# A change to a kernel

A Trainium2 kernel in Tile. Each change is traced through the code before it is run; then its result is given, and at the end why.

## The inputs

From the reference program:

~~~python
D_MODEL = 1024
BATCH = 1
SEQ = 512
DEPTH = 2
CHUNK = 64
N_MIXERS = 2
POOL_WINDOWS = (2, 4, 8, 16)
POOL_GROUPS = len(POOL_WINDOWS)
POOL_GW = D_MODEL // POOL_GROUPS
N_HEADS = 16
HEAD_DIM = D_MODEL // N_HEADS
LEFT_CHUNKS = 8
BAND_CHUNKS = LEFT_CHUNKS + 1
BAND = BAND_CHUNKS * CHUNK
REL_CLIP = 256
D_FF = 2816
CONV_W = 3
N_A = (DEPTH + 1) // 2
N_B = DEPTH // 2
EPS = 1e-6
kernel_name = "hybrid_pool_chunkattn_convffn"
_drawn_inputs = setup_inputs
def setup_inputs(seed: int = 0) -> dict:
    key = jax.random.key(seed)
    ks = jax.random.split(key, 16)
    f32 = jnp.float32
    D, F = D_MODEL, D_FF
    nrm = lambda k, shape, s: jax.random.normal(k, shape, f32) * s
    return {
        "x": nrm(ks[0], (BATCH, SEQ, D), 1.0),
        "mix_norm": 1.0 + nrm(ks[1], (DEPTH, D), 0.02),
        "ffn_norm": 1.0 + nrm(ks[2], (DEPTH, D), 0.02),
        "pool_w": nrm(ks[3], (N_A, POOL_GROUPS, POOL_GW, POOL_GW), POOL_GW ** -0.5),
        "pool_b": nrm(ks[4], (N_A, D), 0.02),
        "pool_scale": 1.0 + nrm(ks[5], (N_A, D), 0.1),
        "attn_wqkv": nrm(ks[6], (N_B, D, 3 * D), D ** -0.5),
        "attn_q_norm": 1.0 + nrm(ks[7], (N_B, HEAD_DIM), 0.02),
        "attn_k_norm": 1.0 + nrm(ks[8], (N_B, HEAD_DIM), 0.02),
        "attn_rel_bias": nrm(ks[9], (N_B, N_HEADS, 2 * REL_CLIP + 1), 0.1),
        "attn_wo": nrm(ks[10], (N_B, D, D), D ** -0.5),
        "ffn_w_gate": nrm(ks[11], (DEPTH, D, F), D ** -0.5),
        "ffn_w_val": nrm(ks[12], (DEPTH, D, F), D ** -0.5),
        "ffn_conv_w": nrm(ks[13], (DEPTH, CONV_W, F), CONV_W ** -0.5),
        "ffn_conv_b": nrm(ks[14], (DEPTH, F), 0.02),
        "ffn_w_out": nrm(ks[15], (DEPTH, F, D), F ** -0.5),
    }
def setup_inputs(seed=0):
    import zlib
    import numpy as np
    out = dict(_drawn_inputs(seed))
    spreads = {}
    factors = {'mix_norm': 3.529,
     'ffn_norm': 3.197,
     'pool_b': 2.811,
     'attn_q_norm': 8.0,
     'attn_k_norm': 8.0,
     'attn_rel_bias': 6.862,
     'ffn_conv_b': 4.829}
    for name, (base, spread) in spreads.items():
        noise = np.random.default_rng([zlib.crc32(name.encode()), seed]).standard_normal(out[name].shape)
        drawn = base * np.exp(spread * noise) if base else spread * noise
        out[name] = __import__('jax').numpy.asarray(drawn.astype(out[name].dtype))
    for name, factor in factors.items():
        out[name] = (out[name] * factor).astype(out[name].dtype)
    return out
~~~

## The kernel

This version passes the check below.

~~~python
from contextlib import ExitStack
import concourse.bass as bass
import concourse.tile as tile
from concourse import mybir
from concourse._compat import with_exitstack
from concourse.masks import make_identity
F32 = mybir.dt.float32
F32R = mybir.dt.float32r
AF = mybir.ActivationFunctionType
OP = mybir.AluOpType
PSUM = bass.MemoryType.PSUM
P = 128
S = 512
D = 1024
KD = D // P
F = 2816
NF = F // P
H = 16
HD = 64
NPAIR = H // 2
TT = S // P
WINDOWS = (2, 4, 8, 16)
PADW = 16
BANDW = P + PADW
EPS = 1e-6
CLIP = 256
RLEN = 639
NEG = -1e30
LAG = 2
BB = 2
AB = 3
HALF = S // 2
GROUPS = ((0, 6), (12, 5))
ONDVE = (1, 2, 3)
WARM = 24
BANKS = {"PQ": 2, "SS": 4}
C_MIXN = (0, 8)
C_FFNN = (16, 24)
C_PB, C_PS = 32, 40
C_CW = (48, 48 + 4 * NF)
C_QN = 48 + 8 * NF
C_KN = C_QN + 1
NCOL = C_KN + 1
@with_exitstack
def trunk(ctx: ExitStack, tc: tile.TileContext, xt, xT, cols, band, edge, poolw, gv, wout, wqk, wv, wo, rel, out):
    nc = tc.nc
    consts = ctx.enter_context(tc.tile_pool(name="consts", bufs=1))
    wp = ctx.enter_context(tc.tile_pool(name="wp", bufs=3))
    act = ctx.enter_context(tc.tile_pool(name="act", bufs=1))
    tmp = ctx.enter_context(tc.tile_pool(name="tmp", bufs=1))
    dram = ctx.enter_context(tc.tile_pool(name="dram", bufs=1, space=bass.MemoryType.DRAM))
    ps = ctx.enter_context(tc.tile_pool(name="ps", bufs=1, space=PSUM))
    X = [act.tile([P, S], F32, name=f"X{k}") for k in range(KD)]
    set1 = [act.tile([P, S], F32R, name=f"one{k}") for k in range(2 * KD)]
    set2 = [act.tile([P, S], F32R, name=f"two{k}") for k in range(2 * KD)]
    def psum(tag, name, bufs=2):
        return ps.tile([P, S], F32, name=name, tag=tag, bufs=bufs)
    def g_tile(name):
        return tmp.tile([P, S], F32, name=name, tag="g", bufs=6)
    def split(raw, hi, lo, eng=None):
        nc.scalar.activation(hi, raw, AF.Copy)
        (eng or nc.vector).tensor_sub(lo, raw, hi.bitcast(F32))
    def split_scaled(src, scale, hi, lo):
        nc.scalar.activation(hi, src, AF.Copy, scale=scale)
        nc.vector.scalar_tensor_tensor(lo, src, scale, hi.bitcast(F32), op0=OP.mult, op1=OP.subtract)
    def load_split(src, n, name, pool=None, eng=None):
        raw = wp.tile([P, 1024], F32, name=f"{name}_r", tag="wr")
        if pool:
            hi, lo = (pool.tile([P, n], F32R, name=f"{name}_{c}") for c in "hl")
        else:
            hi, lo = (wp.tile([P, 1024], F32R, name=f"{name}_{c}", tag=f"w{c}", bufs=2) for c in "hl")
        nc.sync.dma_start(raw[:, :n] if len(src.shape) == 2 else raw.rearrange("p (a b) -> p a b", a=src.shape[1]), src)
        split(raw[:, :n], hi[:, :n], lo[:, :n], eng)
        return hi, lo
    def mm3(o, sh, sl, mh, ml, first, last):
        yield nc.tensor.matmul(o, sh, mh, start=first, stop=False)
        yield nc.tensor.matmul(o, sh, ml, start=False, stop=False)
        yield nc.tensor.matmul(o, sl, mh, start=False, stop=last)
    def run(steps):
        for _ in steps:
            pass
    def rsqrt(a, y, t):
        nc.scalar.activation(t, a, AF.Ln)
        nc.scalar.activation(y, t, AF.Exp, scale=-0.5)
        nc.vector.scalar_tensor_tensor(t, y, -0.5, y, op0=OP.mult, op1=OP.mult)
        nc.vector.tensor_mul(t, t, a)
        nc.vector.scalar_tensor_tensor(y, t, 1.5, y, op0=OP.add, op1=OP.mult)
    def small(name, n, tag="nw"):
        return tmp.tile([P, n], F32, name=name, tag=f"{tag}{n}", bufs=4)
    def sumsq(k, acc, name):
        sq = g_tile(f"{name}_sq{k}") if k else acc
        nc.scalar.activation(sq, X[k], AF.Square)
        if k:
            nc.gpsimd.tensor_add(acc, acc, sq)
    def frame_rstd(acc, name):
        st = psum("P", f"{name}_st")
        for t in range(TT):
            nc.tensor.matmul(st[:, t:t + 1], acc[:, t * P:(t + 1) * P], ones, start=True, stop=True)
        a, y, t_ = (small(f"{name}_{c}", TT) for c in "ayt")
        nc.vector.tensor_scalar(a, st[:, :TT], 1.0 / D, EPS, op0=OP.mult, op1=OP.add)
        rsqrt(a, y, t_)
        return y
    def on_all(y, name):
        rb = psum("S", f"{name}_rb", 4)
        for t in range(TT):
            nc.tensor.transpose(rb[:, t * P:(t + 1) * P], y[:, t:t + 1].to_broadcast([P, P]), ident)
        R = big.tile([P, S], F32, name=f"{name}_R", tag="R")
        nc.vector.tensor_copy(R, rb)
        return R
    def acc_tile(name):
        return big.tile([P, S], F32, name=f"{name}_acc", tag="R")
    def first_weights(l, pool=None):
        return [load_split(gv[l, 0, i], 1024, f"gv{l}_0_{i}", pool, nc.gpsimd if i and l else None) for i in range(2)]
    with tc.tile_pool(name="start", bufs=1) as sp:
        nc.scalar.preload_act_table_set("natural_log_exp_and_others")
        XT = [sp.tile([P, D], F32, name=f"xt{t}") for t in range(TT)]
        for t in range(TT):
            nc.sync.dma_start(XT[t], xt[t])
        col = consts.tile([P, NCOL], F32, name="col")
        edg = consts.tile([PADW, 4, PADW], F32, name="edg")
        bd = sp.tile([P, 4, BANDW], F32, name="bd")
        nc.scalar.dma_start(bd, band)
        nc.scalar.dma_start(edg, edge)
        nc.scalar.dma_start(col, cols)
        ones = consts.tile([P, 1], F32, name="ones")
        nc.vector.memset(ones, 1.0)
        ident = consts.tile([P, P], F32, name="ident")
        make_identity(nc, ident)
        warm = psum("S", "warm", 4)
        for i in range(WARM):
            nc.tensor.matmul(warm[:, :P], ident, ident, start=True, stop=True)
        bdr = [sp.tile([P, S], F32R, name=f"bdr{g}") for g in range(4)]
        for g in range(4):
            nc.gpsimd.memset(bdr[g][:, :P].bitcast(F32), 0.0)
            nc.gpsimd.memset(bdr[g][:, P + BANDW:].bitcast(F32), 0.0)
        for g in range(4):
            nc.gpsimd.tensor_copy(bdr[g][:, P:P + BANDW], bd[:, g, :])
        h0 = sp.tile([PADW, D], F32, name="h0")
        rs0 = []
        for half in range(2):
            ss, a, y, t_ = (small(f"n0{half}_{c}", 2) for c in "sayt")
            junk = [sp.tile([P, D], mybir.dt.bfloat16, name=f"junk{half}_{c}", tag=f"junk{c}") for c in range(2)]
            t = 2 * half
            nc.scalar.activation(junk[0], XT[t], AF.Square, accum_out=ss[:, 0:1])
            nc.vector.tensor_tensor_reduce(out=junk[1], in0=XT[t + 1], in1=XT[t + 1], scale=1.0, scalar=0.0,
                                           op0=OP.mult, op1=OP.add, accum_out=ss[:, 1:2])
            nc.vector.tensor_scalar(a, ss, 1.0 / D, EPS, op0=OP.mult, op1=OP.add)
            rsqrt(a, y, t_)
            rs0.append(y)
        nc.gpsimd.tensor_mul(h0, XT[0][:PADW], rs0[0][:PADW, 0:1].to_broadcast([PADW, D]))
        for b in range(2):
            for t in range(TT):
                i = 2 * t + b
                split_scaled(XT[t][:, b * S:(b + 1) * S], rs0[t // 2][:, t % 2:t % 2 + 1], set2[i], set2[KD + i])
        pw = []
        for g in range(4):
            nc.sync.dma_start(X[2 * g], xT[:, 2 * g, :])
            nc.sync.dma_start(X[2 * g + 1], xT[:, 2 * g + 1, :])
            pw.append(load_split(poolw[:, g, :], 512, f"pw{g}", sp))
        first = first_weights(0)
        bs = consts.tile([P, KD], F32, name="bs")
        nc.gpsimd.tensor_mul(bs, col[:, C_PB:C_PB + KD], col[:, C_PS:C_PS + KD])
        for k in range(KD):
            nc.gpsimd.tensor_add(X[k], X[k], bs[:, k:k + 1].to_broadcast([P, S]))
        for k0 in (0, 4):
            o = {k: psum("S", f"y{k}", 4) if k0 else psum("PQ"[k % 2], f"y{k}") for k in range(k0, k0 + 4)}
            for u0, ts in ((0, (0, 1)), (2, (1, 2, 3))):
                for k in o:
                    f = slice(k % 4 * P, (k % 4 + 1) * P)
                    oc = o[k][:, u0 * P:(u0 + 2) * P]
                    for part in (0, KD):
                        for t in ts:
                            m = bdr[k // 2][:, (1 + u0 - t) * P:(3 + u0 - t) * P]
                            nc.tensor.matmul(oc, set2[part + 2 * t + k // 4][:, f], m, start=part + t == ts[0],
                                             stop=part > 0 and t == ts[-1] and u0 > 0)
                    if u0 == 0:
                        nc.tensor.matmul(o[k][:, :PADW], h0[:, k * P:(k + 1) * P], edg[:, k // 2, :], start=False, stop=True)
                    else:
                        split_scaled(o[k], col[:, C_MIXN[0] + k:C_MIXN[0] + k + 1], set1[k], set1[KD + k])
        for g in range(4):
            hi, lo = (w[:, :512].rearrange("p (c d) -> p c d", c=2) for w in pw[g])
            for j in range(2):
                k = 2 * g + j
                o = psum("PQ"[k % 2], f"po{k}")
                for c in range(2):
                    s = slice(j * P, (j + 1) * P)
                    run(mm3(o, hi[:, c, s], lo[:, c, s], set1[2 * g + c], set1[KD + 2 * g + c], c == 0, c == 1))
                nc.vector.scalar_tensor_tensor(X[k], o, col[:, C_PS + k:C_PS + k + 1], X[k], op0=OP.mult, op1=OP.add)
        rdram = dram.tile([H, RLEN], F32, name="rdram")
        rs = sp.tile([H, RLEN], F32, name="rs")
        nc.scalar.dma_start(rs[:, :384], rel[:, CLIP + 1 - P:])
        nc.gpsimd.tensor_scalar(rs[:, :384], rs[:, :384], -1.0, None, op0=OP.mult)
        nc.gpsimd.tensor_copy(rs[:, 384:], rs[:, 383:384].to_broadcast([H, RLEN - 384]))
        nc.gpsimd.dma_start(rdram, rs)
        gq = consts.tile([P, 2], F32, name="gq")
        nc.gpsimd.tensor_scalar(gq[:, 0:1], col[:, C_QN:C_QN + 1], -0.125, None, op0=OP.mult)
        nc.gpsimd.tensor_copy(gq[:, 1:2], col[:, C_KN:C_KN + 1])
    def prepare(XS, c, name):
        acc = acc_tile(name)
        for k in range(KD):
            split_scaled(X[k], col[:, c + k:c + k + 1], XS[k], XS[KD + k])
        for k in range(KD):
            sumsq(k, acc, name)
        return acc
    def ffn(l, first, pool):
        XS, free = (set1, set2) if l == 0 else (set2, set1)
        acc = prepare(XS, C_FFNN[l], f"f{l}")
        R = None
        def hidden(f):
            nonlocal R
            pgv = []
            for i in range(2):
                hi, lo = load_split(gv[l, f, i], 1024, f"gv{l}_{f}_{i}") if f else first[i]
                o = psum("PQ"[i], f"gv{l}_{f}_{i}")
                for k in range(KD):
                    s = slice(k * P, (k + 1) * P)
                    run(mm3(o, hi[:, s], lo[:, s], XS[k], XS[KD + k], k == 0, k == KD - 1))
                pgv.append(o)
            if f == 0:
                R = on_all(frame_rstd(acc, f"f{l}"), f"f{l}")
            pg, pv = pgv
            cw = [col[:, C_CW[l] + 4 * f + j:C_CW[l] + 4 * f + j + 1] for j in range(4)]
            a = pool.tile([P, 2 + S], F32, name=f"a{f}", tag="a", bufs=2)
            c = g_tile(f"c{f}")
            s_ = g_tile(f"s{f}")
            u = g_tile(f"u{f}")
            nc.gpsimd.memset(a[:, :2], 0.0)
            nc.vector.tensor_mul(a[:, 2:], pg, R)
            nc.scalar.activation(c, a[:, 2:], AF.Identity, scale=cw[2], bias=cw[3])
            nc.vector.scalar_tensor_tensor(c, a[:, 1:1 + S], cw[1], c, op0=OP.mult, op1=OP.add)
            nc.vector.scalar_tensor_tensor(c, a[:, 0:S], cw[0], c, op0=OP.mult, op1=OP.add)
            silu = nc.scalar.activation(s_, c, AF.Silu)
            if l == 0 and f == NF - 1:
                with tc.issue_after(silu.ins):
                    nc.scalar.preload_act_table_set("natural_log_exp_and_others")
            nc.gpsimd.tensor_mul(s_, s_, R)
            nc.vector.tensor_mul(u, pv, s_)
            return u
        slots = [free[:KD], free[KD:]]
        for c in range(2):
            old = [w[c][:, h * S:(h + 1) * S] for w in first for h in range(2)] if l else []
            slots[c] = slots[c] + [pool.tile([P, S], F32R, name=f"u{c}{j}") for j in range(21 - KD - len(old))] + old
        def forms(i, u0, u1):
            (b11, b12), (b21, b22) = ((u[:, :HALF], u[:, HALF:]) for u in (u0, u1))
            t12, t34 = g_tile(f"t12_{i}"), g_tile(f"t34_{i}")
            t1, t2, t3, t4 = t12[:, :HALF], t12[:, HALF:], t34[:, :HALF], t34[:, HALF:]
            nc.vector.tensor_sub(t1, b12, b11)
            nc.vector.tensor_sub(t2, b22, t1)
            nc.vector.tensor_sub(t3, b22, b12)
            nc.vector.tensor_sub(t4, b21, t2)
            where = {}
            for j, (raw, names) in enumerate(((u1, ("b21", "b22")), (t12, ("t1", "t2")), (t34, ("t3", "t4")))):
                hi, lo = (slots[c][3 * i + j] for c in range(2))
                split(raw, hi, lo)
                for q, name in enumerate(names):
                    where[name] = tuple(x[:, q * HALF:(q + 1) * HALF] for x in (hi, lo))
            fs = slice(i % 2 * HALF, (i % 2 + 1) * HALF)
            hi, lo = (slots[c][18 + i // 2][:, fs] for c in range(2))
            split(b11, hi, lo)
            where["b11"] = hi, lo
            return where
        def project(b, m, fm):
            n = m * P
            for dp in range(KD // 2):
                A = {}
                for j, ij in enumerate((3, 2, 0, 1)):
                    A[ij] = t = (wp.tile([P, 1024], F32, name=f"A{ij}", tag="wr") if j % 2 == 0 else
                                 pool.tile([P, 6 * P], F32, name=f"A{ij}", tag="ar", bufs=2))
                    nc.sync.dma_start(t[:, :n], wout[l, dp, :, (2 * b + ij * m) * P:(2 * b + (ij + 1) * m) * P])
                def total(eng, op, x, y, name):
                    t = pool.tile([P, 6 * P], F32, name=name, tag="as", bufs=AB)
                    eng.tensor_tensor(t[:, :n], x[:, :n], y[:, :n], op=op)
                    return t
                d0, d1 = X[2 * dp], X[2 * dp + 1]
                d00, d01, d10, d11 = d0[:, :HALF], d0[:, HALF:], d1[:, :HALF], d1[:, HALF:]
                banks = iter("PQSPQSS")
                def product(w, name):
                    if name in ("t2", "t1", "b22"):
                        hi, lo = (pool.tile([P, 6 * P], F32R, name=f"{name}_{c}", tag=f"b{c}", bufs=BB) for c in "hl")
                    else:
                        hi, lo = (wp.tile([P, 1024], F32R, name=f"{name}_{c}", tag=f"w{c}", bufs=2) for c in "hl")
                    split(w[:, :n], hi[:, :n], lo[:, :n])
                    tag = next(banks)
                    o = psum(tag, f"st_{name}", 4 if tag == "S" else 2)[:, :HALF]
                    for i in range(m):
                        s = slice(i * P, (i + 1) * P)
                        run(mm3(o, hi[:, s], lo[:, s], *fm[i][name], i == 0, i == m - 1))
                    return o
                def add(eng, into, o):
                    eng.tensor_add(into, into, o)
                s1 = total(nc.gpsimd, OP.add, A[2], A[3], "s1")
                s2 = total(nc.vector, OP.subtract, s1, A[0], "s2")
                s3 = total(nc.gpsimd, OP.subtract, A[0], A[2], "s3")
                p1 = product(A[0], "b11")
                add(nc.vector, d00, p1)
                p6 = product(s2, "t2")
                u23 = g_tile("u23")
                u2, u3 = u23[:, :HALF], u23[:, HALF:]
                nc.scalar.activation(u3, p1, AF.Copy)
                nc.vector.tensor_add(u2, u3, p6)
                add(nc.gpsimd, d01, u2)
                p7 = product(s3, "t3")
                nc.vector.tensor_add(u3, u2, p7)
                both = d1.rearrange("p (h t) -> p h t", h=2)
                nc.gpsimd.tensor_add(both, both, u3[:, None, :].to_broadcast([P, 2, HALF]))
                p5 = product(s1, "t1")
                add(nc.vector, d01, p5)
                add(nc.vector, d11, p5)
                s4 = total(nc.vector, OP.subtract, A[1], s2, "s4")
                add(nc.vector, d00, product(A[1], "b21"))
                add(nc.vector, d01, product(s4, "b22"))
                add(nc.vector, d10, product(A[3], "t4"))
                if l == 1 and b + 2 * m == NF:
                    for d in (2 * dp, 2 * dp + 1):
                        for fs in (slice(HALF, S), slice(0, HALF)):
                            nc.sync.dma_start(out[d * P:(d + 1) * P, fs], X[d][:, fs])
        for b, m in GROUPS:
            fm = []
            for i in range(m):
                u0 = hidden(b + i)
                u1 = hidden(b + m + i)
                fm.append(forms(i, u0, u1))
            project(b, m, fm)
    def attention():
        XS = set1
        acc = prepare(XS, C_MIXN[1], "n1")
        O2 = [big.tile([P, S], F32, name=f"o2_{p}") for p in range(NPAIR)]
        PT = [[[big.tile([P, 2, 2 * m + 2, P], F32R, name=f"pt{b}{m}{c}") for c in "hl"] for m in range(2)]
              for b in range(2)]
        for b in range(2):
            for m in range(2):
                for c in range(2):
                    nc.gpsimd.memset(PT[b][m][c][:, 0, 2 * m + 1, :].bitcast(F32), 0.0)
        V = {}
        def products(ov, w, name, at_six=None):
            for kk in range(4):
                hi, lo = load_split(w[kk], 1024, f"{name}_{kk}")
                for c in range(2):
                    k = 2 * kk + c
                    s = slice(c * S, (c + 1) * S)
                    for t in range(TT):
                        q = slice(t * P, (t + 1) * P)
                        yield from mm3(ov[t], XS[k][:, q], XS[KD + k][:, q], hi[:, s], lo[:, s], k == 0, k == KD - 1)
                if kk == 2 and at_six:
                    at_six()
        def project(c, banks="PQ"):
            nonlocal rcol
            ov = [psum(banks[t // 2], f"qk{c}_{t}", BANKS[banks]) for t in range(TT)]
            yield from products(ov, wqk[c], f"wqk{c}", (lambda: keep(range(4))) if c == 3 else None)
            if c == 0:
                rcol = frame_rstd(acc, "n1")
                nc.vector.scalar_tensor_tensor(r2, rcol, 1.0 / HD, rcol, op0=OP.mult, op1=OP.mult)
            ss, a, y, t_ = (small(f"qk{c}_{v}", 8 * TT) for v in "sayt")
            s3, a3, y3 = (v.rearrange("p (t h) -> p t h", t=TT) for v in (ss, a, y))
            for t in range(TT):
                Z[c, t] = z = big.tile([P, 8, HD], F32, name=f"z{c}_{t}", tag="z", bufs=4)
                sq = g_tile(f"zs{c}_{t}")
                nc.scalar.activation(sq, ov[t], AF.Square)
                nc.scalar.activation(z.rearrange("p h d -> p (h d)"), ov[t], AF.Copy)
                nc.vector.tensor_reduce(s3[:, t, :], sq.rearrange("p (h d) -> p h d", d=HD), axis=mybir.AxisListType.X, op=OP.add)
            nc.vector.tensor_mul(a3, s3, r2[:, :, None].to_broadcast([P, TT, 8]))
            nc.vector.tensor_scalar(a, a, EPS, None, op0=OP.add)
            rsqrt(a, y, t_)
            nc.vector.tensor_mul(y3, y3, rcol[:, :, None].to_broadcast([P, TT, 8]))
            for t in range(TT):
                nc.gpsimd.tensor_mul(Z[c, t], Z[c, t], y3[:, t, :, None].to_broadcast([P, 8, HD]))
        def values(half, banks):
            ov = [psum(banks[t // 2], f"v{half}_{t}", BANKS[banks]) for t in range(TT)]
            yield from products(ov, wv[half], f"wv{half}")
            for t in range(TT):
                for hh in range(2):
                    V[t, 2 * half + hh] = vt = set2[(t * 2 + half) * 2 + hh].rearrange("p (h a d) -> p h a d", h=4, a=2)
                    v4 = ov[t][:, hh * 256:(hh + 1) * 256].rearrange("p (h d) -> p h d", d=HD)
                    for e in range(2):
                        split_scaled(v4[:, e::2, :], rcol[:, t:t + 1], vt[:, e::2, e, :], vt[:, e::2, 1 - e, :])
        def output(ps_):
            p0, p1 = ps_[0], ps_[-1] + 1
            n = (p1 - p0) * P
            for d in range(KD):
                nd = D // n
                if d % nd == 0:
                    hi, lo = load_split(wo[d:d + nd, :, p0 * P:p1 * P].rearrange("d p m -> p d m"), D, f"wo{d}_{p0}")
                o = psum("PQ"[d % 2], f"wo{d}_{p0}")
                for p in ps_:
                    s = slice(d % nd * n + (p - p0) * P, d % nd * n + (p - p0 + 1) * P)
                    yield from mm3(o, hi[:, s], lo[:, s], XS[p], XS[KD + p], p == p0, p == p1 - 1)
                nc.vector.tensor_add(X[d], o, X[d])
        def keep(ps_):
            for p in ps_:
                split(O2[p], XS[p], XS[KD + p])
        def outputs():
            yield from output(range(4))
            keep((4, 5))
            yield from output((4, 5))
        def channel_major(p, i):
            zt = psum("S", f"zt{p}_{i}", 4)
            for t in range(TT):
                j = 4 * i + 2 * (p % 2)
                nc.tensor.transpose(zt[:, t * P:(t + 1) * P], Z[p // 2, t][:, j:j + 2, :].rearrange("p h d -> p (h d)"), ident)
            zh = big.tile([P, S], F32R, name=f"zh{p}_{i}", tag="zqk", bufs=8)
            zl = big.tile([P, S], F32R, name=f"zl{p}_{i}", tag="zqk", bufs=8)
            split_scaled(zt, gq[:, i:i + 1], zh, zl)
            QK[p, i] = zh, zl
        def scores(h, t):
            p, e = divmod(h, 2)
            (qh, ql), (kh, kl) = QK[p, 0], QK[p, 1]
            hs = slice(e * HD, (e + 1) * HD)
            if t == 0:
                BT[h] = B = big.tile([P, S], F32, name=f"B{h}", tag="B", bufs=2)
                base = rdram[h, :]
                nc.gpsimd.dma_start(B, bass.AP(tensor=base.tensor, offset=base.offset, ap=[[1, P], [1, S]]))
                nc.gpsimd.memset(B[:HD, :HD], -NEG)
            n = (t + 1) * P
            nw = max(n, 256)
            sc = psum("S", f"sc{h}_{t}", 4)
            run(mm3(sc[:, :nw], qh[hs, t * P:n], ql[hs, t * P:n], kh[hs, :nw], kl[hs, :nw], True, True))
            SM[h, t] = s_ = big.tile([P, S], F32, name=f"sb{h}_{t}", tag="sb", bufs=4)
            mx = tmp.tile([P, 3], F32, name=f"mx{h}_{t}", tag="mx", bufs=4)
            nc.vector.tensor_tensor_reduce(out=s_[:, :n], in0=sc[:, :n], in1=BT[h][:, :n][:, ::-1], scale=1.0,
                                           scalar=3e38, op0=OP.add, op1=OP.min, accum_out=mx[:, 0:1])
            nc.scalar.activation(s_[:, :n], s_[:, :n], AF.Exp, scale=-1.0, bias=mx[:, 0:1], accum_out=mx[:, 1:2])
            nc.vector.reciprocal(mx[:, 2:3], mx[:, 1:2])
            if t in ONDVE:
                nc.vector.tensor_scalar(s_[:, :n], s_[:, :n], mx[:, 2:3], None, op0=OP.mult)
            else:
                nc.scalar.activation(s_[:, :n], s_[:, :n], AF.Copy, scale=mx[:, 2:3])
        def turn(h, t):
            n = (t + 1) * P
            s_ = SM.pop((h, t))
            tp = psum("S", f"tp{h}_{t}", 4)
            for j in range(t + 1):
                nc.tensor.transpose(tp[:, j * P:(j + 1) * P], s_[:, j * P:(j + 1) * P], ident)
            ph, pl = (x[:, t % 2, :t + 1, :].rearrange("p j q -> p (j q)") for x in PT[h % 2][t // 2])
            split(tp[:, :n], ph, pl)
        def mix(h, m):
            p, e = divmod(h, 2)
            hs = slice(e * HD, (e + 1) * HD)
            fs = slice(256 * m, 256 * (m + 1))
            oo = psum("S", f"oo{h}_{m}", 4)
            for j in range(2 * m + 2):
                vv = V[j, h // 4][:, h % 4].rearrange("p a d -> p (a d)")
                for c in range(2):
                    nc.tensor.matmul(oo[:, :256], vv, PT[e][m][c][:, :, j, :],
                                     start=j == 0 and c == 0, stop=j == 2 * m + 1 and c == 1)
            ob = g_tile(f"ob{h}_{m}")
            other = slice(HD - e * HD, 2 * HD - e * HD)
            nc.scalar.activation(ob[hs, :256], oo[other, :256], AF.Copy)
            nc.vector.tensor_add(O2[p][hs, fs], oo[hs, :256], ob[hs, :256])
        Z, QK, BT, SM = {}, {}, {}, {}
        rcol, r2 = None, small("r2", TT)
        run(project(0, "SS"))
        run(values(0, "PQ"))
        for i in range(2):
            channel_major(0, i)
        run(values(1, "SS"))
        tiles_ = [(h, t) for h in range(H) for t in range(TT)]
        nb = len(tiles_)
        fillers = [(project(1), 96, -3, 8), (project(2), 96, 8, 24), (project(3), 96, 24, 40), (outputs(), 144, 40, nb + LAG + 6)]
        with tc.manual_schedule(engines={mybir.EngineType.PE}):
            cur, done = 0, 0
            def fill(upto):
                nonlocal cur, done
                while cur < len(fillers):
                    g, n, a, b = fillers[cur]
                    due = n * (upto - a) / (b - a)
                    while done < min(due, n):
                        next(g)
                        done += 1
                    if upto < b:
                        return
                    run(g)
                    cur, done = cur + 1, 0
            fill(0)
            for i in range(nb + LAG + 2):
                steps = []
                if i < nb:
                    steps.append(lambda: scores(*tiles_[i]))
                if i % 8 in (5, 6) and i + 3 < nb:
                    steps.append(lambda: channel_major(i // 8 + 1, i % 8 - 5))
                j = i - LAG
                if 0 <= j < nb:
                    steps.append(lambda: turn(*tiles_[j]))
                j2 = j - 1
                if 0 <= j2 < nb and j2 % 2:
                    steps.append(lambda: mix(tiles_[j2][0], tiles_[j2][1] // 2))
                for x, step in enumerate(steps):
                    step()
                    fill(i + (x + 1) / len(steps))
            fill(nb + LAG + 6)
        keep((6, 7))
        return output((6, 7))
    with tc.tile_pool(name="b0", bufs=1) as big:
        ffn(0, first, big)
    with tc.tile_pool(name="ba", bufs=1) as big:
        rest = attention()
    with tc.tile_pool(name="b1", bufs=1) as big:
        first = first_weights(1, big)
        run(rest)
        ffn(1, first, big)
def kernel(x, mix_norm, ffn_norm, pool_w, pool_b, pool_scale, attn_wqkv, attn_q_norm, attn_k_norm,
           attn_rel_bias, attn_wo, ffn_w_gate, ffn_w_val, ffn_conv_w, ffn_conv_b, ffn_w_out):
    import numpy as np
    import concourse.bacc as bacc
    from concourse.bass_utils import run_bass_kernel_spmd
    def tiles(v):
        return np.asarray(v).reshape(-1, P).T
    def chunks(w, ko, mo):
        w = np.asarray(w)
        kk, m = w.shape
        return w.reshape(kk // P, P, m // mo, mo).transpose(2, 1, 0, 3).reshape(m // mo, P, (kk // P) * mo)
    xt = np.asarray(x)[0].reshape(TT, P, D)
    lag = np.arange(P + PADW)[None, :] - np.arange(P)[:, None]
    band = np.stack([((lag >= 0) & (lag < w)) / w - (lag == 0) for w in WINDOWS], 1).astype(np.float32)
    i, j = np.arange(PADW)[:, None], np.arange(PADW)[None, :]
    edge = np.stack([np.where((i <= j) & (j < w - 1), 1.0 / (j + 1) - 1.0 / w, 0.0) for w in WINDOWS], 1).astype(np.float32)
    xT = np.asarray(x)[0].T.reshape(KD, P, S).transpose(1, 0, 2)
    cols = [tiles(mix_norm[0]), tiles(mix_norm[1]), tiles(ffn_norm[0]), tiles(ffn_norm[1]),
            tiles(pool_b[0]), tiles(pool_scale[0])]
    for l in range(2):
        per = [np.asarray(ffn_conv_w[l][j]).reshape(NF, P) for j in range(3)] + [np.asarray(ffn_conv_b[l]).reshape(NF, P)]
        cols.append(np.stack(per, 0).transpose(2, 1, 0).reshape(P, 4 * NF))
    cols += [np.concatenate([np.asarray(v[0])] * 2)[:, None] for v in (attn_q_norm, attn_k_norm)]
    poolw = np.asarray(pool_w)[0].reshape(4, 2, P, 256).transpose(2, 0, 1, 3).reshape(P, 4, 512)
    gv = np.stack([np.stack([chunks(ffn_w_gate[l], D, P), chunks(ffn_w_val[l], D, P)], 1) for l in range(2)])
    wout = np.asarray(ffn_w_out).reshape(2, NF, P, KD // 2, 2, P)
    wout = np.concatenate([wout[:, b:b + 2 * m].reshape(2, 2, m, P, KD // 2, 2, P).transpose(0, 4, 3, 5, 1, 2, 6)
                           .reshape(2, KD // 2, P, 4 * m * P) for b, m in GROUPS], 3)
    wqkv = np.asarray(attn_wqkv)[0]
    wqk = wqkv[:, :2 * D].reshape(4, 2, P, 2, 4, 256).transpose(4, 0, 2, 1, 3, 5).reshape(4, 4, P, 2 * S)
    wv = wqkv[:, 2 * D:].reshape(4, 2, P, 2, S).transpose(3, 0, 2, 1, 4).reshape(2, 4, P, 2 * S)
    wo = chunks(np.asarray(attn_wo)[0], D, P)
    rel = np.asarray(attn_rel_bias)[0]
    arrays = {"xt": xt, "xT": xT, "cols": np.concatenate(cols, 1), "band": band, "edge": edge, "poolw": poolw, "gv": gv, "wout": wout,
              "wqk": wqk, "wv": wv, "wo": wo, "rel": rel}
    arrays = {k: np.ascontiguousarray(v) for k, v in arrays.items()}
    nc = bacc.Bacc("TRN2", target_bir_lowering=False, num_devices=1)
    args = [nc.dram_tensor(k, v.shape, mybir.dt.from_np(v.dtype), kind="ExternalInput").ap() for k, v in arrays.items()]
    res = nc.dram_tensor("outT", (D, S), F32, kind="ExternalOutput").ap()
    with tile.TileContext(nc) as tc:
        trunk(tc, *args, res)
    r = run_bass_kernel_spmd(nc, [arrays], core_ids=[0])
    return np.ascontiguousarray(r.results[0]["outT"].T)[None]
~~~

## The check

Each version is built for the chip and then run in the instruction-level simulator with its race detector on. The run must end, and the outputs must be finite and agree with the reference within bounds. A version can fail by a data race, a semaphore race, a deadlock, NaN or inf, wrong values, a read of memory that it has not written, or a refusal by the build. The simulator fills memory that was never written with NaN and refuses most reads of bytes that still belong to an earlier tile. Tile gives a tile its slot at its first write; tiles of one tag take their slots in the order in which the code first writes them, while other ready work may be reordered; a deadlock over slots is found when the kernel is built.

## Change 1, to the kernel above

~~~diff
--- before.py
+++ after.py
@@ -27,11 +27,28 @@
 RLEN = 639
 NEG = -1e30
 LAG = 2
+LAGM = 2
 BB = 2
+FE = (7.5, 23.5, 39.5)
+FD = 0
+FO = LAG + 6
+CM = (5, 6)
+PQK = (1, 2, 3)
+PWO = (0, 4)
+PKEEP = (0, 1, 2, 3)
+HT = 0
+HS = 0
+HM = 0
+HZ = 0
+HP1 = 0
+HP2 = 0
+BF = ("t1", "b22", "t3")
+BN = ("t2", "t1", "b22")
+FIRST = (0,)
 AB = 3
 HALF = S // 2
 GROUPS = ((0, 6), (12, 5))
-ONDVE = (1, 2, 3)
+ONDVE = (2, 3)
 WARM = 24
 BANKS = {"PQ": 2, "SS": 4}
 C_MIXN = (0, 8)
@@ -70,7 +87,8 @@
         else:
             hi, lo = (wp.tile([P, 1024], F32R, name=f"{name}_{c}", tag=f"w{c}", bufs=2) for c in "hl")
         nc.sync.dma_start(raw[:, :n] if len(src.shape) == 2 else raw.rearrange("p (a b) -> p a b", a=src.shape[1]), src)
-        split(raw[:, :n], hi[:, :n], lo[:, :n], eng)
+        with tc.high_priority(offset=HP1):
+            split(raw[:, :n], hi[:, :n], lo[:, :n], eng)
         return hi, lo
     def mm3(o, sh, sl, mh, ml, first, last):
         yield nc.tensor.matmul(o, sh, mh, start=first, stop=False)
@@ -93,7 +111,7 @@
         if k:
             nc.gpsimd.tensor_add(acc, acc, sq)
     def frame_rstd(acc, name):
-        st = psum("P", f"{name}_st")
+        st = psum("S", f"{name}_st", 4)
         for t in range(TT):
             nc.tensor.matmul(st[:, t:t + 1], acc[:, t * P:(t + 1) * P], ones, start=True, stop=True)
         a, y, t_ = (small(f"{name}_{c}", TT) for c in "ayt")
@@ -107,8 +125,6 @@
         R = big.tile([P, S], F32, name=f"{name}_R", tag="R")
         nc.vector.tensor_copy(R, rb)
         return R
-    def acc_tile(name):
-        return big.tile([P, S], F32, name=f"{name}_acc", tag="R")
     def first_weights(l, pool=None):
         return [load_split(gv[l, 0, i], 1024, f"gv{l}_0_{i}", pool, nc.gpsimd if i and l else None) for i in range(2)]
     with tc.tile_pool(name="start", bufs=1) as sp:
@@ -181,7 +197,7 @@
             hi, lo = (w[:, :512].rearrange("p (c d) -> p c d", c=2) for w in pw[g])
             for j in range(2):
                 k = 2 * g + j
-                o = psum("PQ"[k % 2], f"po{k}")
+                o = psum("PQPQPQSS"[k], f"po{k}", 4 if k > 5 else 2)
                 for c in range(2):
                     s = slice(j * P, (j + 1) * P)
                     run(mm3(o, hi[:, c, s], lo[:, c, s], set1[2 * g + c], set1[KD + 2 * g + c], c == 0, c == 1))
@@ -196,7 +212,7 @@
         nc.gpsimd.tensor_scalar(gq[:, 0:1], col[:, C_QN:C_QN + 1], -0.125, None, op0=OP.mult)
         nc.gpsimd.tensor_copy(gq[:, 1:2], col[:, C_KN:C_KN + 1])
     def prepare(XS, c, name):
-        acc = acc_tile(name)
+        acc = g_tile(f"{name}_acc")
         for k in range(KD):
             split_scaled(X[k], col[:, c + k:c + k + 1], XS[k], XS[KD + k])
         for k in range(KD):
@@ -206,19 +222,28 @@
         XS, free = (set1, set2) if l == 0 else (set2, set1)
         acc = prepare(XS, C_FFNN[l], f"f{l}")
         R = None
-        def hidden(f):
-            nonlocal R
-            pgv = []
+        order = [f for b, m in GROUPS for i in range(m) for f in (b + i, b + m + i)]
+        chunks = [(f, i) for f in order for i in range(2)]
+        ready = dict(zip(chunks, first))
+        ends = [4 * GROUPS[0][1], len(chunks)]
+        def weights(n):
+            if n < len(chunks) and chunks[n] not in ready:
+                f, i = chunks[n]
+                ready[f, i] = load_split(gv[l, f, i], 1024, f"gv{l}_{f}_{i}")
+        def products(f, late=False):
             for i in range(2):
-                hi, lo = load_split(gv[l, f, i], 1024, f"gv{l}_{f}_{i}") if f else first[i]
-                o = psum("PQ"[i], f"gv{l}_{f}_{i}")
+                n = chunks.index((f, i))
+                weights(n)
+                hi, lo = ready.pop((f, i))
+                tag = "P" if i == 0 else "S" if late else "Q"
+                o = psum(tag, f"gv{l}_{f}_{i}", 4 if tag == "S" else 2)
                 for k in range(KD):
                     s = slice(k * P, (k + 1) * P)
                     run(mm3(o, hi[:, s], lo[:, s], XS[k], XS[KD + k], k == 0, k == KD - 1))
-                pgv.append(o)
-            if f == 0:
-                R = on_all(frame_rstd(acc, f"f{l}"), f"f{l}")
-            pg, pv = pgv
+                if n + 1 not in ends:
+                    weights(n + 1)
+                yield o
+        def hidden(f, pg, pv):
             cw = [col[:, C_CW[l] + 4 * f + j:C_CW[l] + 4 * f + j + 1] for j in range(4)]
             a = pool.tile([P, 2 + S], F32, name=f"a{f}", tag="a", bufs=2)
             c = g_tile(f"c{f}")
@@ -240,25 +265,26 @@
         for c in range(2):
             old = [w[c][:, h * S:(h + 1) * S] for w in first for h in range(2)] if l else []
             slots[c] = slots[c] + [pool.tile([P, S], F32R, name=f"u{c}{j}") for j in range(21 - KD - len(old))] + old
-        def forms(i, u0, u1):
-            (b11, b12), (b21, b22) = ((u[:, :HALF], u[:, HALF:]) for u in (u0, u1))
-            t12, t34 = g_tile(f"t12_{i}"), g_tile(f"t34_{i}")
-            t1, t2, t3, t4 = t12[:, :HALF], t12[:, HALF:], t34[:, :HALF], t34[:, HALF:]
+        def half(i, j):
+            return tuple(slots[c][18 + i // 2][:, (i % 2) * HALF:(i % 2 + 1) * HALF] if j is None else slots[c][3 * i + j // 2][:, j % 2 * HALF:(j % 2 + 1) * HALF] for c in range(2))
+        def forms(i, u0):
+            b11, b12 = u0[:, :HALF], u0[:, HALF:]
+            t1x, t23 = g_tile(f"t1_{i}"), g_tile(f"t23_{i}")
+            t1, t4, t2, t3 = t1x[:, :HALF], t1x[:, HALF:], t23[:, :HALF], t23[:, HALF:]
+            where = {"b11": half(i, None), "t1": half(i, 2), "t4": half(i, 3), "t2": half(i, 4), "t3": half(i, 5),
+                     "b21": half(i, 0), "b22": half(i, 1)}
             nc.vector.tensor_sub(t1, b12, b11)
+            split(b11, *where["b11"])
+            split(t1, *where["t1"])
+            u1 = yield
+            b21, b22 = u1[:, :HALF], u1[:, HALF:]
+            split(u1, *(slots[c][3 * i] for c in range(2)))
             nc.vector.tensor_sub(t2, b22, t1)
             nc.vector.tensor_sub(t3, b22, b12)
+            split(t23, *(slots[c][3 * i + 2] for c in range(2)))
             nc.vector.tensor_sub(t4, b21, t2)
-            where = {}
-            for j, (raw, names) in enumerate(((u1, ("b21", "b22")), (t12, ("t1", "t2")), (t34, ("t3", "t4")))):
-                hi, lo = (slots[c][3 * i + j] for c in range(2))
-                split(raw, hi, lo)
-                for q, name in enumerate(names):
-                    where[name] = tuple(x[:, q * HALF:(q + 1) * HALF] for x in (hi, lo))
-            fs = slice(i % 2 * HALF, (i % 2 + 1) * HALF)
-            hi, lo = (slots[c][18 + i // 2][:, fs] for c in range(2))
-            split(b11, hi, lo)
-            where["b11"] = hi, lo
-            return where
+            split(t4, *where["t4"])
+            yield where
         def project(b, m, fm):
             n = m * P
             for dp in range(KD // 2):
@@ -275,11 +301,12 @@
                 d00, d01, d10, d11 = d0[:, :HALF], d0[:, HALF:], d1[:, :HALF], d1[:, HALF:]
                 banks = iter("PQSPQSS")
                 def product(w, name):
-                    if name in ("t2", "t1", "b22"):
+                    if name in (BF if dp in FIRST else BN):
                         hi, lo = (pool.tile([P, 6 * P], F32R, name=f"{name}_{c}", tag=f"b{c}", bufs=BB) for c in "hl")
                     else:
                         hi, lo = (wp.tile([P, 1024], F32R, name=f"{name}_{c}", tag=f"w{c}", bufs=2) for c in "hl")
-                    split(w[:, :n], hi[:, :n], lo[:, :n])
+                    with tc.high_priority(offset=HP2):
+                        split(w[:, :n], hi[:, :n], lo[:, :n])
                     tag = next(banks)
                     o = psum(tag, f"st_{name}", 4 if tag == "S" else 2)[:, :HALF]
                     for i in range(m):
@@ -291,25 +318,34 @@
                 s1 = total(nc.gpsimd, OP.add, A[2], A[3], "s1")
                 s2 = total(nc.vector, OP.subtract, s1, A[0], "s2")
                 s3 = total(nc.gpsimd, OP.subtract, A[0], A[2], "s3")
-                p1 = product(A[0], "b11")
-                add(nc.vector, d00, p1)
-                p6 = product(s2, "t2")
+                s4 = total(nc.vector, OP.subtract, A[1], s2, "s4")
                 u23 = g_tile("u23")
                 u2, u3 = u23[:, :HALF], u23[:, HALF:]
-                nc.scalar.activation(u3, p1, AF.Copy)
-                nc.vector.tensor_add(u2, u3, p6)
-                add(nc.gpsimd, d01, u2)
-                p7 = product(s3, "t3")
-                nc.vector.tensor_add(u3, u2, p7)
                 both = d1.rearrange("p (h t) -> p h t", h=2)
-                nc.gpsimd.tensor_add(both, both, u3[:, None, :].to_broadcast([P, 2, HALF]))
-                p5 = product(s1, "t1")
-                add(nc.vector, d01, p5)
-                add(nc.vector, d11, p5)
-                s4 = total(nc.vector, OP.subtract, A[1], s2, "s4")
-                add(nc.vector, d00, product(A[1], "b21"))
-                add(nc.vector, d01, product(s4, "b22"))
-                add(nc.vector, d10, product(A[3], "t4"))
+                def p1():
+                    p1 = product(A[0], "b11")
+                    add(nc.vector, d00, p1)
+                    nc.scalar.activation(u3, p1, AF.Copy)
+                def p6():
+                    p6 = product(s2, "t2")
+                    nc.vector.tensor_add(u2, u3, p6)
+                    add(nc.gpsimd, d01, u2)
+                def p7():
+                    p7 = product(s3, "t3")
+                    nc.vector.tensor_add(u3, u2, p7)
+                    (nc.vector if dp == KD // 2 - 1 else nc.gpsimd).tensor_add(both, both, u3[:, None, :].to_broadcast([P, 2, HALF]))
+                def p5():
+                    p5 = product(s1, "t1")
+                    add(nc.vector, d01, p5)
+                    add(nc.vector, d11, p5)
+                def p2():
+                    add(nc.vector, d00, product(A[1], "b21"))
+                def p3():
+                    add(nc.vector, d01, product(s4, "b22"))
+                def p4():
+                    add(nc.vector, d10, product(A[3], "t4"))
+                for step in ((p1, p5, p2, p3, p6, p7, p4) if dp in FIRST else (p1, p6, p7, p5, p2, p3, p4)):
+                    step()
                 if l == 1 and b + 2 * m == NF:
                     for d in (2 * dp, 2 * dp + 1):
                         for fs in (slice(HALF, S), slice(0, HALF)):
@@ -317,9 +353,14 @@
         for b, m in GROUPS:
             fm = []
             for i in range(m):
-                u0 = hidden(b + i)
-                u1 = hidden(b + m + i)
-                fm.append(forms(i, u0, u1))
+                f0, f1 = b + i, b + m + i
+                p0 = list(products(f0))
+                if f0 == 0:
+                    R = on_all(frame_rstd(acc, f"f{l}"), f"f{l}")
+                u0 = hidden(f0, *p0)
+                fs = forms(i, u0)
+                next(fs)
+                fm.append(fs.send(hidden(f1, *products(f1, True))))
             project(b, m, fm)
     def attention():
         XS = set1
@@ -332,28 +373,26 @@
                 for c in range(2):
                     nc.gpsimd.memset(PT[b][m][c][:, 0, 2 * m + 1, :].bitcast(F32), 0.0)
         V = {}
-        def products(ov, w, name, at_six=None):
+        def products(ov, w, name, eng=None):
             for kk in range(4):
-                hi, lo = load_split(w[kk], 1024, f"{name}_{kk}")
+                hi, lo = load_split(w[kk], 1024, f"{name}_{kk}", eng=eng)
                 for c in range(2):
                     k = 2 * kk + c
                     s = slice(c * S, (c + 1) * S)
                     for t in range(TT):
                         q = slice(t * P, (t + 1) * P)
                         yield from mm3(ov[t], XS[k][:, q], XS[KD + k][:, q], hi[:, s], lo[:, s], k == 0, k == KD - 1)
-                if kk == 2 and at_six:
-                    at_six()
         def project(c, banks="PQ"):
             nonlocal rcol
             ov = [psum(banks[t // 2], f"qk{c}_{t}", BANKS[banks]) for t in range(TT)]
-            yield from products(ov, wqk[c], f"wqk{c}", (lambda: keep(range(4))) if c == 3 else None)
+            yield from products(ov, wqk[c], f"wqk{c}", nc.gpsimd if c in PQK else None)
             if c == 0:
                 rcol = frame_rstd(acc, "n1")
                 nc.vector.scalar_tensor_tensor(r2, rcol, 1.0 / HD, rcol, op0=OP.mult, op1=OP.mult)
             ss, a, y, t_ = (small(f"qk{c}_{v}", 8 * TT) for v in "sayt")
             s3, a3, y3 = (v.rearrange("p (t h) -> p t h", t=TT) for v in (ss, a, y))
             for t in range(TT):
-                Z[c, t] = z = big.tile([P, 8, HD], F32, name=f"z{c}_{t}", tag="z", bufs=4)
+                Z[c, t] = z = big.tile([P, 8, HD], F32, name=f"z{c}_{t}", tag="z", bufs=7)
                 sq = g_tile(f"zs{c}_{t}")
                 nc.scalar.activation(sq, ov[t], AF.Square)
                 nc.scalar.activation(z.rearrange("p h d -> p (h d)"), ov[t], AF.Copy)
@@ -379,18 +418,14 @@
             for d in range(KD):
                 nd = D // n
                 if d % nd == 0:
-                    hi, lo = load_split(wo[d:d + nd, :, p0 * P:p1 * P].rearrange("d p m -> p d m"), D, f"wo{d}_{p0}")
+                    hi, lo = load_split(wo[d:d + nd, :, p0 * P:p1 * P].rearrange("d p m -> p d m"), D, f"wo{d}_{p0}", eng=nc.gpsimd if p0 in PWO else None)
                 o = psum("PQ"[d % 2], f"wo{d}_{p0}")
                 for p in ps_:
                     s = slice(d % nd * n + (p - p0) * P, d % nd * n + (p - p0 + 1) * P)
                     yield from mm3(o, hi[:, s], lo[:, s], XS[p], XS[KD + p], p == p0, p == p1 - 1)
                 nc.vector.tensor_add(X[d], o, X[d])
-        def keep(ps_):
-            for p in ps_:
-                split(O2[p], XS[p], XS[KD + p])
         def outputs():
             yield from output(range(4))
-            keep((4, 5))
             yield from output((4, 5))
         def channel_major(p, i):
             zt = psum("S", f"zt{p}_{i}", 4)
@@ -399,7 +434,8 @@
                 nc.tensor.transpose(zt[:, t * P:(t + 1) * P], Z[p // 2, t][:, j:j + 2, :].rearrange("p h d -> p (h d)"), ident)
             zh = big.tile([P, S], F32R, name=f"zh{p}_{i}", tag="zqk", bufs=8)
             zl = big.tile([P, S], F32R, name=f"zl{p}_{i}", tag="zqk", bufs=8)
-            split_scaled(zt, gq[:, i:i + 1], zh, zl)
+            with tc.high_priority(offset=HZ):
+                split_scaled(zt, gq[:, i:i + 1], zh, zl)
             QK[p, i] = zh, zl
         def scores(h, t):
             p, e = divmod(h, 2)
@@ -416,14 +452,15 @@
             run(mm3(sc[:, :nw], qh[hs, t * P:n], ql[hs, t * P:n], kh[hs, :nw], kl[hs, :nw], True, True))
             SM[h, t] = s_ = big.tile([P, S], F32, name=f"sb{h}_{t}", tag="sb", bufs=4)
             mx = tmp.tile([P, 3], F32, name=f"mx{h}_{t}", tag="mx", bufs=4)
-            nc.vector.tensor_tensor_reduce(out=s_[:, :n], in0=sc[:, :n], in1=BT[h][:, :n][:, ::-1], scale=1.0,
-                                           scalar=3e38, op0=OP.add, op1=OP.min, accum_out=mx[:, 0:1])
-            nc.scalar.activation(s_[:, :n], s_[:, :n], AF.Exp, scale=-1.0, bias=mx[:, 0:1], accum_out=mx[:, 1:2])
-            nc.vector.reciprocal(mx[:, 2:3], mx[:, 1:2])
-            if t in ONDVE:
-                nc.vector.tensor_scalar(s_[:, :n], s_[:, :n], mx[:, 2:3], None, op0=OP.mult)
-            else:
-                nc.scalar.activation(s_[:, :n], s_[:, :n], AF.Copy, scale=mx[:, 2:3])
+            with tc.high_priority(offset=HS):
+                nc.vector.tensor_tensor_reduce(out=s_[:, :n], in0=sc[:, :n], in1=BT[h][:, :n][:, ::-1], scale=1.0,
+                                               scalar=3e38, op0=OP.add, op1=OP.min, accum_out=mx[:, 0:1])
+                nc.scalar.activation(s_[:, :n], s_[:, :n], AF.Exp, scale=-1.0, bias=mx[:, 0:1], accum_out=mx[:, 1:2])
+                nc.vector.reciprocal(mx[:, 2:3], mx[:, 1:2])
+                if t in ONDVE:
+                    nc.vector.tensor_scalar(s_[:, :n], s_[:, :n], mx[:, 2:3], None, op0=OP.mult)
+                else:
+                    nc.scalar.activation(s_[:, :n], s_[:, :n], AF.Copy, scale=mx[:, 2:3])
         def turn(h, t):
             n = (t + 1) * P
             s_ = SM.pop((h, t))
@@ -431,7 +468,8 @@
             for j in range(t + 1):
                 nc.tensor.transpose(tp[:, j * P:(j + 1) * P], s_[:, j * P:(j + 1) * P], ident)
             ph, pl = (x[:, t % 2, :t + 1, :].rearrange("p j q -> p (j q)") for x in PT[h % 2][t // 2])
-            split(tp[:, :n], ph, pl)
+            with tc.high_priority(offset=HT):
+                split(tp[:, :n], ph, pl)
         def mix(h, m):
             p, e = divmod(h, 2)
             hs = slice(e * HD, (e + 1) * HD)
@@ -444,8 +482,9 @@
                                      start=j == 0 and c == 0, stop=j == 2 * m + 1 and c == 1)
             ob = g_tile(f"ob{h}_{m}")
             other = slice(HD - e * HD, 2 * HD - e * HD)
-            nc.scalar.activation(ob[hs, :256], oo[other, :256], AF.Copy)
-            nc.vector.tensor_add(O2[p][hs, fs], oo[hs, :256], ob[hs, :256])
+            with tc.high_priority(offset=HM):
+                nc.scalar.activation(ob[hs, :256], oo[other, :256], AF.Copy)
+                nc.vector.tensor_add(O2[p][hs, fs], oo[hs, :256], ob[hs, :256])
         Z, QK, BT, SM = {}, {}, {}, {}
         rcol, r2 = None, small("r2", TT)
         run(project(0, "SS"))
@@ -455,9 +494,9 @@
         run(values(1, "SS"))
         tiles_ = [(h, t) for h in range(H) for t in range(TT)]
         nb = len(tiles_)
-        fillers = [(project(1), 96, -3, 8), (project(2), 96, 8, 24), (project(3), 96, 24, 40), (outputs(), 144, 40, nb + LAG + 6)]
+        fillers = [(project(1), 96, -3, FE[0]), (project(2), 96, FE[0] + FD, FE[1]), (project(3), 96, FE[1] + FD, FE[2]), (outputs(), 144, FE[2] + FD, nb + FO)]
         with tc.manual_schedule(engines={mybir.EngineType.PE}):
-            cur, done = 0, 0
+            cur, done, kept = 0, 0, 0
             def fill(upto):
                 nonlocal cur, done
                 while cur < len(fillers):
@@ -471,23 +510,26 @@
                     run(g)
                     cur, done = cur + 1, 0
             fill(0)
-            for i in range(nb + LAG + 2):
+            for i in range(nb + LAG + LAGM):
                 steps = []
                 if i < nb:
                     steps.append(lambda: scores(*tiles_[i]))
-                if i % 8 in (5, 6) and i + 3 < nb:
-                    steps.append(lambda: channel_major(i // 8 + 1, i % 8 - 5))
+                if i % 8 in CM and i + 3 < nb:
+                    steps.append(lambda: channel_major(i // 8 + 1, CM.index(i % 8)))
                 j = i - LAG
                 if 0 <= j < nb:
                     steps.append(lambda: turn(*tiles_[j]))
-                j2 = j - 1
+                j2 = j - LAGM
                 if 0 <= j2 < nb and j2 % 2:
                     steps.append(lambda: mix(tiles_[j2][0], tiles_[j2][1] // 2))
                 for x, step in enumerate(steps):
                     step()
                     fill(i + (x + 1) / len(steps))
-            fill(nb + LAG + 6)
-        keep((6, 7))
+                while 8 * kept + 7 <= j2 and (cur == 3 or cur == 2 and done >= 24 * (kept // 2 + 1)):
+                    split(O2[kept], XS[kept], XS[KD + kept], nc.gpsimd if kept in PKEEP else None)
+                    kept += 1
+            fill(nb + FO)
+        assert kept == NPAIR
         return output((6, 7))
     with tc.tile_pool(name="b0", bufs=1) as big:
         ffn(0, first, big)
@@ -536,7 +578,7 @@
     nc = bacc.Bacc("TRN2", target_bir_lowering=False, num_devices=1)
     args = [nc.dram_tensor(k, v.shape, mybir.dt.from_np(v.dtype), kind="ExternalInput").ap() for k, v in arrays.items()]
     res = nc.dram_tensor("outT", (D, S), F32, kind="ExternalOutput").ap()
-    with tile.TileContext(nc) as tc:
+    with tile.TileContext(nc, schedule_with_timeline_sim=True) as tc:
         trunk(tc, *args, res)
     r = run_bass_kernel_spmd(nc, [arrays], core_ids=[0])
     return np.ascontiguousarray(r.results[0]["outT"].T)[None]
~~~

### Trace

1. Hunks in order.
 - Constants: LAGM, FE, FD, FO, CM, BF, BN, FIRST and zero offsets are added; `ONDVE` loses 1.
 - `load_split`: its split is wrapped in `high_priority(offset=0)`.
 - `frame_rstd`: `st` moves from tag P to tag S (4 banks).
 - `acc_tile` is gone; `acc` is now a tile of tag g (6 slots).
 - `po6`, `po7` move to S.
 - ffn: `weights`/`products` prefetch through tags wr, wh, wl; late value products use S; `hidden` takes its banks as arguments.
 - `forms` becomes a generator with a new slot packing.
 - ffn `project`: s4 is computed early on tag as (3 slots); dp 0 runs in another order with other b/w tags; the last dp adds `both` on Vector.
 - Attention: gpsimd splits, z bufs 4 to 7, `keep` replaced by a `kept` loop, mix lag 1 to 2, filler ends moved.
 - `TileContext(nc, schedule_with_timeline_sim=True)`.

2. Names. `acc_tile` was called only in `prepare`, now `g_tile`. `keep` and `at_six` have no caller left. `def p1(): p1 = product(...)` binds a local inside, and the step tuple reads the outer function. `R` is assigned in the ffn body and read by `hidden` as a closure, after `on_all` for f0 == 0. `half` in ffn is local. The meaning of `high_priority` and of the new `TileContext` argument is not printed; no verdict rests on them.

3. `acc` on tag g: does holding it starve `sumsq`? acc takes one slot; sq1 to sq7 share five, each freed by `nc.gpsimd.tensor_add(acc, acc, sq)`. The scheduler allocates from a free pool, so sq6 takes a freed slot rather than waiting for acc's. In ffn acc dies in `frame_rstd`, before the first `hidden`. Closed.

4. `st` on S within `project(0, "SS")`. Four `ov` tiles hold all four S banks when `frame_rstd` asks for a fifth. Does freeing an `ov` depend on `rcol`? Its readers are `nc.scalar.activation(sq, ov[t], AF.Square)` and the Copy into z. Neither uses rcol or r2. Square needs a g slot: acc holds one, five are free. z has 7 slots. `tensor_reduce` frees sq with no rcol either. These ACT instructions stand later in the code, but they are ready work on another engine, and this call is outside `manual_schedule`. So ov[0] is read, its bank frees, st is written, rcol follows. `values(0, "PQ")` needs rcol only to drain P and Q. The S order ov, st, zt0, zt1, v1 has no cycle. In ffn the f0 products sit in P and Q, so st and rb find S free.

5. ffn prefetch. Group 0 order is 0,6,1,7,...,5,11, and `chunks` has 44 entries. `first` fills (0,0) and (0,1). n=0: weights(1) is already ready. n=1: weights(2) loads (6,0) after chunk 1's matmuls; chunk 0's w slot can free. A middle n=10 loads 11 beside 10: two slots, both served. n=23: 24 is in `ends`, so nothing is held across `project`. n=24 loads itself. n=43: 44 is in `ends`. No popped chunk is reloaded. The last f is 12+5+4=21, so the silu preload hook still fires.

6. `forms` packing. j 0,1 go to slot 3i, 2,3 to 3i+1, 4,5 to 3i+2. `split(u1, slots[3i])` gives b21, b22. `split(t23, slots[3i+2])` gives t2, t3, matching halves 4 and 5. t1 and t4 are split separately into halves 2 and 3. t4 is written by `tensor_sub(t4, b21, t2)` before its split, so no unwritten half is read. b11 goes to 18+i//2, at most 20. In layer 1, slot 18 is the second half of first[0]; `list(products(f0))` has issued both chunks' reads before `hidden` and `forms` write it. Live g tiles at worst: u0, t1x, c, s_, u1, with t23 as the sixth. `next`, then `send`, returns `where`. Closed.

7. ffn `project` with s1, s2, s3, s4 on three slots. s4 must wait for s1 or s3, because it reads s2 itself. dp 0: p5's split of s1 uses tag b and needs nothing from s4; s1 frees and s4 takes it. dp 1: p7's split of s3, or p5's of s1, frees one. Do w or b slots block those splits? dp 0: b has t1, b22, t3; w has b11, b21, t2, t4; t1 is first in b. dp 1: w has b11 then t3, b has t2 then t1, all before b22. Their PE products need no s4. No cycle, as Tile can let the splits pass the waiting s4.

8. Sums in `project`. u3 = p1, u2 = u3 + p6, u3 = u2 + p7, d10 and d11 += u3; p5 to d01 and d11; b21 to d00; b22 to d01; t4 to d10. In both step orders p1 precedes p6 and p6 precedes p7. The `both` operands are in SBUF, legal on Vector. The output DMA follows all steps.

9. `kept` overwrites XS, which project(3) still reads. Each kk covers two k with 24 matmuls, and `mm3` yields after issuing. The guard `done >= 24 * (kept // 2 + 1)` with cur == 2 means XS[kept] and XS[KD+kept] have been read by issued matmuls; Tile orders the write behind them. By hand: due = 6(upto-23.5). i=27, upto 28: done 27, j2=23, so kept 0 and 1. i=31: done 51, kept 2. i=35: j2=31, kept 3.

10. Are splits issued before the output reads? `outputs()` starts at 39.5, after kept 3 at i=35. XS[4] comes at i=43 and XS[5] at i=51; output((4,5)) begins at step 96, near upto 61.2. XS[6] at i=59, XS[7] at i=67, the last trip (64+2+2-1), with j2=63. The assert sees 8. i=66 has empty `steps`, so its division never runs.

11. mix lag 2. j2=4h+2m+1 while turns have reached 4h+2m+3; PT[h%2][m] is rewritten only for head h+2, eight tiles apart. O2[p] is complete at j2=8p+7, in `steps` ahead of the `kept` loop. tp, sc and oo release in PE order without needing a later PE instruction. channel_major(2) at i=13 follows project(1), finished at 7.5; p=4 at 29 follows 23.5; p=6 at 45 follows 39.5. Z of the previous c is read by i=6, 22, 38, before the next z writes.

12. Space in attention. O2 16384, PT 24576, z 14336, zqk 16384, B 4096, sb 8192: 83968 bytes. Common pools: wp 28672, act 81920, g 12288, about 2700 of consts and small tiles. Total about 209548, under about 212,800. The ffn pool, unchanged in size, is a, R, ar, as, b, first and u = 4160+2048+6144+9216+12288+16384+36864 = 87104, larger than 83968, so attention is not the peak. PSUM stays 2+2+4 banks.

13. Engines. The gpsimd splits read raw, hi, O2 and write F32R in SBUF; none touches PSUM, which the Trainium skill's PSUM page forbids to GpSimd. `split` of zt and tp stays on Vector. t=1 normalisation on ACT is a Copy with a [P,1] scale, as t=0 has.

14. Weighing. No fault is found. The riskiest new access is st as a fifth S tile in project(0); `nc.scalar.activation(sq, ov[t], AF.Square)` and the z copy, free of rcol, close it. Next is the XS overwrite, closed by the `done` guard. Residual doubt lies in the scheduler switch. The forecast is a pass.

Verdict before the run: it passes the check (chance of passing: 86 in 100).

### Result

The version passed the check.

## Why change 1 passed

A near version deadlocked:

~~~text
DeadlockException: Deadlock detected!
Tile B7_5337 (needed by I-5338, InstDMACopy from kernel.py::453) is waiting for a slot of tag 'B' of pool 'ba' (bufs=2); all of that tag's slots are held by B5_5049, B6_5222.
Tile z2_0_5118 (needed by I-5121, InstActivation from kernel.py::400) is waiting for a slot of tag 'z' of pool 'ba' (bufs=4); all of that tag's slots are held by z1_0_4617, z1_1_4622, z1_2_4627, z1_3_4632.
Tile qk3_0_5160 (needed by I-5170, InstMatmult from kernel.py::94) is waiting for a slot of tag 'P' of pool 'ps' (bufs=2); all of that tag's slots are held by qk2_0_4659, qk2_1_4660.
[cut]
~~~

From that version to this one (the hunks that bear on the fault; 5 others are left out):

~~~diff
--- before.py
+++ after.py
@@ -28,7 +28,7 @@
 NEG = -1e30
 LAG = 2
-LAGM = 1
+LAGM = 2
 BB = 2
-FE = (7, 22, 38)
+FE = (7.5, 23.5, 39.5)
 FD = 0
 FO = LAG + 6
@@ -395,5 +393,5 @@
             s3, a3, y3 = (v.rearrange("p (t h) -> p t h", t=TT) for v in (ss, a, y))
             for t in range(TT):
-                Z[c, t] = z = big.tile([P, 8, HD], F32, name=f"z{c}_{t}", tag="z", bufs=4)
+                Z[c, t] = z = big.tile([P, 8, HD], F32, name=f"z{c}_{t}", tag="z", bufs=7)
                 sq = g_tile(f"zs{c}_{t}")
                 nc.scalar.activation(sq, ov[t], AF.Square)
~~~

The easiest place to break was the tag-`z` hand-over between projections. Tile's slot rule decides it: a slot frees only after its tile's last reader. PE follows code order here (`manual_schedule`).

The last readers of `Z[1, t]` are the transposes of `channel_major(3, 1)`, at i=22. In the near version, `FE = (7, 22, 38)` let `fill(22)`, at the end of i=21, finish `project(2)`. Its `z2_0` copy then needed a slot while `z1_0` to `z1_3` held all four. That copy is a reader of `qk2_0`, so tag P stayed full. At i=22 the fill after `scores` put `qk3_0`'s matmul on PE ahead of those transposes. These are the message's z and P lines. B7 waiting on B5 and B6 is likely downstream, through stalled PE scores. The end at 38 against i=38 repeats the pattern.

Now `FE = (7.5, 23.5, 39.5)` ends each projection in i=7, 23 or 39, after the reads at i=6, 22 and 38. The original ends 8, 24 and 40 protected its four slots. `bufs=7` adds room; either change alone is not run.

The printed hunks do not show whether the near version still called the original's `keep(range(4))` inside `project(3)`. If it did, its ends 22 and 38 put that call just past 34, before the last `mix` into `O2[3]` at i=34. The `8 * kept + 7 <= j2` guard of this version rules that out; no run shown tests it.

On a chip. No chip run of this version is shown, and a pass in the simulator leaves that open.

The trace in hindsight. Step 11 decided it: "Z of the previous c is read by i=6, 22, 38, before the next z writes" is exactly the order the near version broke at 22. Steps 9 and 10 recount correctly: 27, 51 and the last split at i=67. Step 14 ranked `st` and the XS overwrite above the z hand-over that the near run shows to be fragile, though step 11 had closed it. The pass settles the doubts over the fifth S tile and the scheduler switch for this build only; the switch rested on unprinted behaviour.

To carry over. When interleaved generator work gets new end points, compare the iteration where each tail writes a shared tag with the iteration of the old tiles' last readers. Check whether in-order PE work waiting on that tail precedes those readers.
